# A change to a kernel

A Trainium2 kernel in raw Bass. Each change is traced through the code before it is run; then its result is given, and at the end why.

## The inputs

From the reference program:

~~~python
D_MODEL = 2048
BATCH = 1
SEQ = 256
DEPTH = 1
CHUNK = 64
Q_BLOCK = 128
PLE_DIM = 256
FOX_HEADS = 8
FOX_HEAD_DIM = D_MODEL // 16
GLA_HEADS = 4
GLA_KEY_DIM = D_MODEL // 16
GLA_VAL_DIM = D_MODEL // 8
GLA_GATE_RANK = 16
GLA_GATE_TAU = 16.0
D_FF = ((8 * D_MODEL // 3 + 255) // 256) * 256
EPS = 1e-6
FOX_W = FOX_HEADS * FOX_HEAD_DIM
GLA_KW = GLA_HEADS * GLA_KEY_DIM
GLA_VW = GLA_HEADS * GLA_VAL_DIM
IN_SPLITS = (FOX_W, FOX_W, FOX_W, FOX_HEADS, GLA_KW, GLA_KW, GLA_VW, GLA_VW, GLA_GATE_RANK)
D_IN = sum(IN_SPLITS)
kernel_name = "hybrid_fox_gla_macaron_ple"
_drawn_inputs = setup_inputs
def setup_inputs(seed: int = 0) -> dict:
    key = jax.random.key(seed)
    ks = iter(jax.random.split(key, 32))
    f32 = jnp.float32
    def w(shape, fan_in):
        return jax.random.normal(next(ks), (DEPTH,) + shape, f32) * (fan_in ** -0.5)
    def gain(shape):
        return 1.0 + 0.05 * jax.random.normal(next(ks), shape, f32)
    def bias(shape, mean=0.0, std=0.01):
        return mean + std * jax.random.normal(next(ks), shape, f32)
    return {
        "x": jax.random.normal(next(ks), (BATCH, SEQ, D_MODEL), f32),
        "p": jax.random.normal(next(ks), (DEPTH, BATCH, SEQ, PLE_DIM), f32),
        "ffn1_norm": gain((DEPTH, D_MODEL)),
        "ffn1_w_gate": w((D_MODEL, D_FF), D_MODEL),
        "ffn1_w_up": w((D_MODEL, D_FF), D_MODEL),
        "ffn1_w_down": w((D_FF, D_MODEL), D_FF),
        "mix_norm": gain((DEPTH, D_MODEL)),
        "w_in": w((D_MODEL, D_IN), D_MODEL),
        "fox_forget_bias": bias((DEPTH, FOX_HEADS), mean=3.0, std=0.1),
        "gla_gate_up": w((GLA_GATE_RANK, GLA_KW), GLA_GATE_RANK),
        "gla_gate_bias": bias((DEPTH, GLA_KW)),
        "gla_head_norm": gain((DEPTH, GLA_VAL_DIM)),
        "w_branch_fox": w((FOX_W, D_MODEL), FOX_W),
        "w_branch_gla": w((GLA_VW, D_MODEL), GLA_VW),
        "w_merge_gate": w((D_MODEL, 2 * D_MODEL), D_MODEL),
        "b_merge_gate": bias((DEPTH, 2 * D_MODEL)),
        "w_out": w((D_MODEL, D_MODEL), D_MODEL),
        "ffn2_norm": gain((DEPTH, D_MODEL)),
        "ffn2_w_gate": w((D_MODEL, D_FF), D_MODEL),
        "ffn2_w_up": w((D_MODEL, D_FF), D_MODEL),
        "ffn2_w_down": w((D_FF, D_MODEL), D_FF),
        "ple_norm": gain((DEPTH, D_MODEL)),
        "w_ple_proj": w((PLE_DIM, D_MODEL), PLE_DIM),
        "w_ple_gate": w((D_MODEL, D_MODEL), D_MODEL),
        "final_norm": gain((D_MODEL,)),
    }
def setup_inputs(seed=0):
    import zlib
    import numpy as np
    out = dict(_drawn_inputs(seed))
    spreads = {}
    factors = {'fox_forget_bias': 43.144,
     'gla_gate_bias': 8.0,
     'gla_head_norm': 4.05,
     'b_merge_gate': 8.0,
     'ffn2_norm': 3.282,
     'ple_norm': 143.998}
    for name, (base, spread) in spreads.items():
        noise = np.random.default_rng([zlib.crc32(name.encode()), seed]).standard_normal(out[name].shape)
        drawn = base * np.exp(spread * noise) if base else spread * noise
        out[name] = __import__('jax').numpy.asarray(drawn.astype(out[name].dtype))
    for name, factor in factors.items():
        out[name] = (out[name] * factor).astype(out[name].dtype)
    return out
~~~

## The kernel

This version passes the check below. Parts that the changes do not touch are left out, as marked.

~~~python
from collections import namedtuple
from contextlib import ExitStack
import numpy as np
import concourse.bass as bass
from concourse import mybir
P = 128
F32 = mybir.dt.float32
F32R = mybir.dt.float32r
ALU = mybir.AluOpType
ACT = mybir.ActivationFunctionType
AX_X = mybir.AxisListType.X
TOK = 256
TT = TOK // P
D = 2048
KD = D // P
# ... lines 16 to 27 left out
COLS = 512
BK = 2
RING = 4
NEG = -3.0e38
FQ, FK, FV, GQ, GK, GV, GR = 0, 8, 16, 24, 28, 32, 40
SLABS = 48
FLOG = 3 * HEADS * DH
GLA0 = FLOG + HEADS
GDOWN = GLA0 + 2 * GH * DK + 2 * GH * DV
# ... lines 37 to 42 stand in the diff
TALL = 5
HID = 16
NEXT_OF = {"ffn1": "project", "ffn2": "ple"}
FIRST = {"ffn1": 1, "ffn2": 0}
Pair = namedtuple("Pair", "kind part n units kt0")
def ffn_pairs():
    pairs, j = [], 0
    for part, ups in enumerate(PARTS):
        kt0 = 4 * sum(PARTS[:part])
        pairs += [Pair("up", part, j + n, UNITS, 4 * n) for n in range(ups)]
# ... lines 53 to 62 left out
Item = namedtuple("Item", "kind pair unit at quad quad_free raw raw_free raw_split raw_count trio trio_free trio_count step")
# ... lines 64 to 81 left out
def padded(n):
    return -(-n // RING) * RING
# ... lines 84 to 90 left out
def starts():
    block, group, b, g = {}, {}, 0, 0
    for name, (n, nb) in PHASES.items():
        block[name], group[name] = b, g
        b += n * nb if nb else padded(ffn_items(name)) + (FIRST_BLOCKS if name == "ffn1" else 0)
# ... lines 96 to 110 left out
def item_tables(block):
    counts, steps, stages, after = {"raw": [0] * TALL, "trio": [0] * US}, 0, {}, {}
    for name, first in FIRST.items():
        b0 = block[name] + (FIRST_BLOCKS if name == "ffn1" else 0)
# ... lines 115 to 121 left out
        for i in range(first, PAIRS):
            stage = []
            for kind, pair, u in stage_of(name, i):
                q = quads[at - b0]
                raw, r_free, r_split, r_count, trio, t_free, t_count, step = None, 0, 0, 0, None, 0, 0, 0
                if kind != "B":
                    raw = slots[slot]
# ... lines 129 to 149 left out
        after[block[NEXT_OF[name]]] = (raw_free[0:2], split_after)
    return stages, after
def build(nc, x, x_turned, all_gains, p, ffn1_up, ffn1_w_down, w_in,
# ... lines 153 to 155 left out
    BLOCK, GROUP, TURN, END = starts()
# ... lines 157 to 179 left out
    x_tm = x[0].rearrange("(t p) d -> p t d", p=P)
    out_tm = out[0].rearrange("(t p) d -> p t d", p=P)
    with ExitStack() as ctx:
        def sb(name, shape, dt=F32):
            return ctx.enter_context(nc.sbuf_tensor(name, shape, dt))
# ... lines 185 to 195 left out
        def sem(name):
            return ctx.enter_context(nc.semaphore(name))
# ... lines 198 to 200 left out
        x_hi, x_lo = x_both[:, 0:KD, :], x_both[:, KD:, :]
# ... lines 202 to 206 left out
        raw, raw_r = shared(("raw", [P, RING, BK, COLS], F32), ("raw_r", [P, RING, BK, COLS], F32R))
        w_lo, lo_raw = shared(("w_lo", [P, RING, BK, COLS], F32R), ("lo_raw", [P, RING, BK, COLS], F32))
        w_hi = sb("w_hi", [P, RING, BK, COLS], F32R)
# ... lines 210 to 215 left out
        minus_half = sb("minus_half", [P, 2])
# ... lines 217 to 222 left out
        merge_bias = in_room(0, 2 * COLS).rearrange("p (a c) -> p a c", a=2)
# ... lines 224 to 240 left out
        def hi_quad(name, q):
            return tiles_in(w_hi)[:, 4 * q:4 * q + 4, :] if q < 2 else more(name)[1][:, 4 * q - 4:4 * q, :]
        def tall(name, q, split):
            if q < 2:
                return tiles_in((raw, raw_r)[split])[:, 4 * q:4 * q + 4, :]
            if q < 4:
                return tiles_in((lo_raw, w_lo)[split])[:, 4 * q - 8:4 * q - 4, :]
            return more(name)[split][:, 0:4, :]
        def later_tiles(name, trio, split):
            if trio == 0:
                return (more(name)[split][:, 12:15, :],)
            if trio == 1:
                return ((room, room_r)[split][:, 8:11, :],)
            return (corner, corner_r)[split].rearrange("p (a c) -> p a c", a=2), more(name)[split][:, 15:16, :]
        def raw_parts(name, it):
            return later_tiles(name, it.trio, 0) if it.kind == "B" else (tall(name, it.raw, 0),)
        def lo_parts(name, it):
            return later_tiles(name, it.trio, 1) if it.kind == "B" else (tall(name, it.raw, 1),)
# ... lines 259 to 266 left out
        x_t = slab[:, SLABS - KD:, :, :].rearrange("p k t c -> p k (t c)")
# ... lines 268 to 270 left out
        thin_raw = thin_flat[:, 0:KD * THIN].rearrange("p (k c) -> p k c", k=KD)
# ... lines 272 to 278 left out
        acc = [ctx.enter_context(nc.psum_tensor(f"acc{i}", [P, COLS], F32)) for i in range(4)]
        turn_bank = [ctx.enter_context(nc.psum_tensor(f"turn{i}", [P, COLS], F32)) for i in range(2)]
        fox_bank = [ctx.enter_context(nc.psum_tensor(f"fox{i}", [P, COLS], F32)) for i in range(2)]
        x_banks, y_banks = acc, [*turn_bank, *fox_bank]
# ... lines 283 to 288 left out
        sums_made, sums_hi, sums_lo = sem("sums_made"), sem("sums_hi"), sem("sums_lo")
        raw_full = [sem(f"raw_full{i}") for i in range(RING)]
        hi_split = sem("hi_split")
        lo_split = sem("lo_split")
        multiplied = sem("multiplied")
        read_out = sem("read_out")
        turned = sem("turned")
# ... lines 296 to 302 stand in the diff
        ident_ready, consts = sem("ident_ready"), sem("consts")
        pool_chain = sem("pool_chain")
        silu_done = sem("silu_done")
        sumsq_done = sem("sumsq_done")
        meansq_done, rstd_done = sem("meansq_done"), sem("rstd_done")
        sigmoid_done = sem("sigmoid_done")
        dve_chain = sem("dve_chain")
# ... lines 310 to 332 left out
        ple_banks = {"acc0": acc[0:2], "acc2": acc[2:4], "fox": fox_bank}
        def chunk_rows(c):
            return slice((c % 2) * CHUNK, (c % 2) * CHUNK + CHUNK), c // 2
        block = ctx.enter_context(nc.Block())
        @block.sync
        def _(sp):
            def slot_free(blk):
                first = blk - blk % RING
                if first in AFTER:
                    sp.wait_ge(multiplied, AFTER[first][0][blk % RING // 2])
                else:
                    sp.wait_ge(lo_split, blk - RING + 1)
            def load(blk, src):
                if blk >= RING:
                    slot_free(blk)
                sp.dma_start(raw[:, blk % RING, :, :], src.rearrange("(k p) c -> p k c", p=P))\
                  .then_inc(raw_full[blk % RING], 32)
            def feed_forward(name, w_up, w_down):
                if name == "ffn1":
                    sp.dma_start(raw[:, 0, 0, :], w_up[0, 0, :, 0, :]).then_inc(first_raw, 16)
                    sp.dma_start(raw[:, 0, 1, :], w_up[0, 0, :, 2, :]).then_inc(raw_full[0], 32)
# ... lines 354 to 369 stand in the diff
                        if it.kind == "B":
                            continue
                        if it.raw_split > 0:
                            sp.wait_ge(lo_split, it.raw_split)
                        if it.raw_free > 0:
                            sp.wait_ge(multiplied, it.raw_free)
                        to = tall(name, it.raw, 0)
                        if pair.kind == "up":
                            source = w_up[pair.n, it.unit]
                            first, second = source[:, 0:2, :], source[:, 2:4, :]
                        else:
                            r = (pair.kt0 + BK * it.unit) * P
                            columns = slice(2 * COLS * pair.n, 2 * COLS * (pair.n + 1))
                            source = w_down[0, r:r + BK * P, columns].rearrange("(k p) c -> p k c", p=P)
                            first, second = [w_down[0, r + k * P:r + (k + 1) * P, columns]
                                             .rearrange("p (t c) -> p t c", t=2) for k in range(BK)]
                            if it.kind == "S":
                                to = to.rearrange("p (k t) c -> p k (t c)", k=BK)
                        if it.kind == "S":
                            sp.dma_start(to, source).then_inc(tall_full[it.raw], 16)
                        if it.kind == "A":
                            sp.dma_start(to[:, 0:3:2, :], first).then_inc(tall_full[it.raw], 16)
                            if it.trio_free > 0:
                                sp.wait_ge(multiplied, it.trio_free)
                            sp.dma_start(later_tiles(name, it.trio, 0)[0][:, 0:2, :], second).then_inc(trio_full[it.trio], 16)
            def plain(blk, w, row, col):
                load(blk, w[0, row:row + BK * P, col:col + COLS])
            feed_forward("ffn1", ffn1_up, ffn1_w_down)
            for g in range(12):
                col = COLS * g + (HEADS if g >= 6 else 0)
                for j in range(8):
                    plain(BLOCK["project"] + 8 * g + j, w_in, BK * P * j, col)
            for g in range(8):
                for j in range(8):
                    plain(BLOCK["merge"] + 8 * g + j, w_merge_gate, BK * P * j, COLS * g)
            for c in range(4):
                for n, w in enumerate((w_branch_fox, w_branch_gla)):
                    for j in range(4):
                        plain(BLOCK["branch"] + 8 * c + 4 * n + j, w, BK * P * j, COLS * c)
            for g in range(4):
                for j in range(8):
                    plain(BLOCK["out"] + 8 * g + j, w_out, BK * P * j, COLS * g)
            feed_forward("ffn2", ffn2_up, ffn2_w_down)
            for kind, c, first, _ in PLE_GROUPS:
                if kind == "E":
                    plain(BLOCK["ple"] + first, w_ple_proj, 0, COLS * c)
                else:
                    for j in range(8):
                        plain(BLOCK["ple"] + first + j, w_ple_gate, BK * P * j, COLS * c)
            for t in range(TT):
                for n in range(2):
                    for ready, c in ((out_ready_act, n), (out_ready_dve, 2 + n)):
                        sp.wait_ge(ready, 2 * t + n + 1)
                        columns = slice(COLS * c, COLS * (c + 1))
                        sp.dma_start(out_tm[:, t, columns], h[:, t, columns]).then_inc(stored, 16)
            sp.wait_ge(stored, 16 * 4 * TT)
        @block.gpsimd
        def _(pool):
            def select(ap, pattern, base, channel, fill, op=ALU.is_ge):
                nc.gpsimd.affine_select(out=ap, in_=ap, pattern=pattern, compare_op=op, fill=fill,
                                        base=base, channel_multiplier=channel).then_inc(pool_chain, 1)
            def root(n):
                pool.wait_ge(meansq_done, n + 1)
                nc.gpsimd.tensor_tensor(rstd[:], meansq[:], minus_half[:], ALU.pow).then_inc(rstd_done, 1)
            nc.gpsimd.memset(ident[:], 0.0).then_inc(pool_chain, 1)
            pool.wait_ge(pool_chain, 1)
            select(ident[:], [[-1, P]], 0, 1, 1.0, ALU.not_equal)
            pool.wait_ge(pool_chain, 2)
            nc.gpsimd.memset(minus_half[:], -0.5).then_inc(ident_ready, 1)
            root(0)
            pool.wait_ge(multiplied, BLOCK["project"])
            nc.gpsimd.memset(ones[:], 1.0).then_inc(pool_chain, 1)
            nc.gpsimd.memset(up_to[:], 1.0).then_inc(pool_chain, 1)
            nc.gpsimd.memset(later_in_chunk[:], 1.0).then_inc(pool_chain, 1)
            nc.gpsimd.memset(causal[:], 0.0).then_inc(pool_chain, 1)
            nc.gpsimd.memset(in_chunk[:], 1.0).then_inc(pool_chain, 1)
            pool.wait_ge(pool_chain, 7)
            select(up_to[:], [[1, P]], 0, -1, 0.0)
# ... lines 448 to 465 left out
            def load_bias(g):
                if g >= 2:
                    pool.wait_ge(read_out, GROUP["merge"] + g - 1)
                pool.dma_start(merge_bias[:, g % 2, :],
                               b_merge_gate[0:1, COLS * g:COLS * (g + 1)].to_broadcast([P, COLS]))\
# ... lines 471 to 507 left out
            last_part = next(i for i, pair in enumerate(PAIR) if pair.part == len(PARTS) - 1)
            pool.wait_ge(multiplied, STAGES["ffn2"][last_part][0].at)
            pool.dma_start(p_tm, p[0, 0].rearrange("(t p) c -> p t c", p=P)).then_inc(tail_full, 16)
            pool.wait_ge(multiplied, BLOCK["ple"])
# ... lines 512 to 518 left out
        def _(act):
# ... lines 520 to 524 left out
            def split(blk, slot, full):
                act.wait_ge(raw_full[slot], 32 * full)
                if not isinstance(blk, int) or blk >= RING:
                    act.wait_ge(multiplied, split_after(blk) if isinstance(blk, int) else blk - RING + 1)
                nc.scalar.activation(w_hi[:, slot, :, :], raw[:, slot, :, :], ACT.Copy).then_inc(hi_split, 1)
            def splits(blk, j0, j1, full=None):
                for j in range(j0, j1):
                    if full is None:
                        split(blk + j, (blk + j) % RING, filled(blk + j))
                    else:
                        split(blk + j, j % RING, full + j // RING)
            def turn_gained(t, hi, kt, gain):
                act.wait_ge(turned, t + 1 - TURNS["x"])
                for k in range(2):
                    last = nc.scalar.activation(hi[:, kt + k, :], turn_bank[t % 2][:, k * TOK:(k + 1) * TOK],
                                                ACT.Copy, scale=gains[:, gain + kt + k:gain + kt + k + 1])
                last.then_inc(turned_hi, 1)
            def turn_plain(t, bank, out_ap):
                act.wait_ge(turned, t + 1 - TURNS["x"])
                nc.scalar.activation(out_ap, turn_bank[bank][:, :].rearrange("p (k c) -> p k c", k=2), ACT.Copy)\
                    .then_inc(turned_hi, 1)
            def square_tile(c, t):
                made = nc.scalar.activation(scratch[:, t, :], h[:, t, COLS * c:COLS * (c + 1)], ACT.Square,
# ... lines 548 to 553 left out
            def silu(after, name, pair):
                act.wait_ge(multiplied, after)
# ... lines 556 to 558 left out
                for ct in range(2):
                    for t in range(TT):
                        last = nc.scalar.activation(scratch[:, t, ct * TOK:(ct + 1) * TOK], banks[2 * ct + t][:, 0:TOK], ACT.Silu,
                                                    scale=rstd[:, t:t + 1])
                    last.then_inc(silu_done, 1)
            def split_item(name, it):
                if it.kind == "S":
                    act.wait_ge(tall_full[it.raw], 16 * it.raw_count)
                if it.kind == "A":
                    act.wait_ge(steps_made, it.step)
                act.wait_ge(multiplied, it.quad_free)
# ... lines 570 to 575 left out
            def copy_parts(name, pair):
                last_shared = [it for it in STAGES[name][pair - 1 - FIRST[name]] if it.kind == "A"][-1]
                act.wait_ge(multiplied, last_shared.at + 1)
# ... lines 579 to 586 left out
            def split_sums(name, pair, u):
                n = sum_number(name, pair, u)
                act.wait_ge(sums_made, n + 1)
                nc.scalar.activation(sums_of(pair, u)[0], m1_copy.rearrange("p (s c) -> p s c", s=4), ACT.Copy).then_inc(sums_hi, 1)
                split_sums_so_far[0] = n + 1
            def turn_hidden(name, pair):
                for ct in range(2):
                    t = UP_TURN[name] + 2 * PAIR[pair].n + ct
                    act.wait_ge(turned, t + 1 - TURNS["x"])
                    kt, bank = PAIR[pair].kt0 + 2 * ct, banks_of(name, pair)[2 * ct][:, :].rearrange("p (k c) -> p k c", k=2)
                    if kt < BK * HS:
                        nc.scalar.activation(hid_full[:, kt // BK, :, :], bank, ACT.Copy)
                    nc.scalar.activation(slab_r[:, kt:kt + 2, :], bank, ACT.Copy).then_inc(turned_hi, 1)
            def feed_forward(name, normed, hi, gain, rows=None, p_turn=False):
                for n, stage in enumerate(STAGES[name]):
                    i = FIRST[name] + n
                    for k, it in enumerate(stage):
                        split_item(name, it)
                        if k == 0 and shared_units(name, i):
                            copy_parts(name, i)
                        if k == 1 and i > 0 and PAIR[i - 1].kind == "up":
                            if i == 1:
                                act.wait_ge(rstd_done, normed)
# ... lines 610 to 617 stand in the diff
                            split_sums(name, i + 2, 0)
                        if i in LAST_UP and k == 3:
                            split_sums(name, i + 1, 1)
                        if i == PAIRS - 1 and k == 3:
                            if p_turn:
                                turn_plain(TURN["p"], TURN["p"] % 2, p_hi)
                            turn_rows("down" + name[-1], 0, hi, gain)
                        if i == PAIRS - 1 and k == 5:
                            turn_rows("down" + name[-1], 1, hi, gain)
            def turn_rows(name, c, hi, gain):
# ... lines 628 to 630 left out
                for k in range(2):
                    turn_gained(TURN[name] + 2 * c + k, hi, 4 * c + 2 * k, gain)
            def x_part(kt):
                made = nc.scalar.activation(x_hi[:, kt, :], x_t[:, kt, :], ACT.Copy, scale=gains[:, kt:kt + 1])
                if kt % BK == BK - 1:
                    made.then_inc(turned_hi, 1)
                return made
            act.dma_start(x_t[:, 0:BK, :], x_turned[:, 0:BK, :]).then_inc(x_t_full[0], 16)
            act.dma_start(gains[:], all_gains).then_inc(gains_full, 16)
            act.wait_ge(warm_ready, 1)
            nc.scalar.activation(row_inv[:, 0:1], warm[:, 0:1], ACT.Copy)
            b = BLOCK["ffn1"]
            act.wait_ge(first_raw, 16)
            nc.scalar.activation(w_hi[:, 0, 0, :], raw[:, 0, 0, :], ACT.Copy).then_inc(first_hi, 1)
            act.wait_ge(gains_full, 16)
            act.wait_ge(x_t_full[0], 16)
            x_part(0).then_inc(first_hi, 1)
# ... lines 648 to 660 stand in the diff
                    if c > 0:
                        act.wait_ge(sumsq_done, c)
                square_tile(c, t)
            feed_forward("ffn1", 1, x_hi, KD)
            b, g0 = BLOCK["project"], GROUP["project"]
            def project_out(after, bank, slab0, func=ACT.Copy):
                act.wait_ge(multiplied, after)
                for t in range(TT):
                    last = nc.scalar.activation(slab[:, bass.ds(slab0, 4), t, :],
                                                acc[bank + t][:, :].rearrange("p (s c) -> p s c", s=4),
# ... lines 671 to 673 left out
            turn_rows("down1", 2, x_hi, KD)
            splits(b, 2, 6)
            turn_rows("down1", 3, x_hi, KD)
# ... lines 677 to 729 left out
            def fox_exponentials(head):
                act.wait_ge(fox_max, head + 1)
                for n, sl in enumerate((slice(0, P), slice(P, 3 * P))):
# ... lines 733 to 823 left out
            def ple_gate(c):
# ... lines 825 to 827 left out
                act.wait_ge(multiplied, BLOCK["ple"] + first + 8)
# ... lines 829 to 831 left out
            def ple_embedding(c):
                _, _, first, banks = next(x for x in PLE_GROUPS if x[:2] == ("E", c))
                act.wait_ge(multiplied, BLOCK["ple"] + first + 1)
# ... lines 835 to 885 left out
        def _(dve):
# ... lines 887 to 891 left out
            def split(blk, slot):
                dve.wait_ge(hi_split, blk + 1)
                nc.vector.tensor_tensor(w_lo[:, slot, :, :], raw[:, slot, :, :], w_hi[:, slot, :, :].bitcast(F32),
                                        ALU.subtract).then_inc(lo_split, 1)
            def splits(blk, j0, j1, slot0=None):
                for j in range(j0, j1):
                    split(blk + j, (blk + j) % RING if slot0 is None else (slot0 + j) % RING)
            def turn_gained(t, hi, lo, kt, gain):
                dve.wait_ge(turned_hi, t + 1)
# ... lines 901 to 905 left out
                last.then_inc(turned_lo, 1)
            def turn_plain(t, bank, hi_ap, lo_ap):
                dve.wait_ge(turned_hi, t + 1)
                nc.vector.tensor_tensor(lo_ap, turn_bank[bank][:, :].rearrange("p (k c) -> p k c", k=2),
                                        hi_ap.bitcast(F32), ALU.subtract).then_inc(turned_lo, 1)
# ... lines 911 to 925 left out
            def turn_hidden(name, pair):
                for ct in range(2):
                    t, kt = UP_TURN[name] + 2 * PAIR[pair].n + ct, PAIR[pair].kt0 + 2 * ct
                    dve.wait_ge(turned_hi, t + 1)
                    nc.vector.tensor_tensor(slab_r[:, HID + kt:HID + kt + 2, :],
                                            banks_of(name, pair)[2 * ct][:, :].rearrange("p (k c) -> p k c", k=2),
                                            slab_r[:, kt:kt + 2, :].bitcast(F32), ALU.subtract).then_inc(turned_lo, 1)
            def split_item(name, it):
# ... lines 934 to 939 left out
                last.then_inc(lo_split, item_counts(name, it))
            def make_steps(name, it):
                dve.wait_ge(tall_full[it.raw], 16 * it.raw_count)
                dve.wait_ge(trio_full[it.trio], 16 * it.trio_count)
                q, later = tall(name, it.raw, 0), later_tiles(name, it.trio, 0)
# ... lines 945 to 959 left out
            def make_sums(name, pair, u, hi=None, lo=None):
                if last_added[0] > 0:
                    dve.wait_ge(combined, last_added[0])
                if PAIR[pair].kind == "down":
                    first_up = sum(PARTS[:PAIR[pair].part])
                    dve.wait_ge(turned_lo, UP_TURN[name] + 2 * first_up + u + 1)
                if PAIR[pair].kind == "up":
                    full, kts = m5_copy.rearrange("p (k c) -> p k c", k=2), slice(BK * u, BK * (u + 1))
                    after_own(nc.vector.tensor_tensor(full, hi[:, kts, :].bitcast(F32), lo[:, kts, :].bitcast(F32), ALU.add))
                else:
                    full = hid_full[:, u, :, :]
                to = m1_copy.rearrange("p (s c) -> p s c", s=4)
                a11, a21, a12, a22 = full[:, 0, 0:P], full[:, 0, P:], full[:, 1, 0:P], full[:, 1, P:]
                nc.vector.tensor_tensor(to[:, 2, :], a11, a21, ALU.subtract)
                after_own(nc.vector.tensor_tensor(to[:, 0, :], a21, a22, ALU.add))
                after_own(nc.vector.tensor_tensor(to[:, 1, :], to[:, 0, :], a11, ALU.subtract))
                nc.vector.tensor_tensor(to[:, 3, :], a12, to[:, 1, :], ALU.subtract).then_inc(sums_made, 1)
                dve.wait_ge(sums_made, sum_number(name, pair, u) + 1)
            def split_sums(name, pair, u):
                n = sum_number(name, pair, u)
                dve.wait_ge(sums_hi, n + 1)
                to_hi, to_lo = sums_of(pair, u)
                nc.vector.tensor_tensor(to_lo, m1_copy.rearrange("p (s c) -> p s c", s=4), to_hi.bitcast(F32),
                                        ALU.subtract).then_inc(sums_lo, 1)
                dve.wait_ge(sums_lo, n + 1)
            def add_rows(c, banks, factor):
                for t in range(TT):
                    rows = h[:, t, COLS * c:COLS * (c + 1)]
# ... lines 988 to 990 left out
            def rows_out(c, after, factor):
                dve.wait_ge(multiplied, after)
                add_rows(c, acc[2 * (c % 2):2 * (c % 2) + 2], factor)
            def turn_rows(name, c, hi, lo, gain):
                for k in range(2):
                    turn_gained(TURN[name] + 2 * c + k, hi, lo, 4 * c + 2 * k, gain)
            def feed_forward(name, hi, lo, next_hi, next_lo, gain, first_rows=None, later_rows=None, p_turn=False):
                for n, stage in enumerate(STAGES[name]):
                    i = FIRST[name] + n
                    for k, it in enumerate(stage):
# ... lines 1001 to 1006 left out
                            combine(name, i)
                        if k == 1 and i > 0 and PAIR[i - 1].kind == "up":
                            hidden_out(name, i - 1)
                        if k == 1 and i > 0 and PAIR[i - 1].kind == "down":
                            dve.wait_ge(multiplied, stage[0].at)
                            for ct in range(2):
# ... lines 1013 to 1022 stand in the diff
                            make_sums(name, i + 2, 0)
                        if i + 1 in LAST_UP and k == sum_made_at(i) + 1:
                            split_sums(name, i + 2, 0)
                        if i in LAST_UP and k == 2:
                            make_sums(name, i + 1, 1)
                        if i in LAST_UP and k == 3:
                            split_sums(name, i + 1, 1)
# ... lines 1030 to 1037 left out
            def x_part(kt):
                return nc.vector.scalar_tensor_tensor(out=x_lo[:, kt, :], in0=x_t[:, kt, :], scalar=gains[:, kt:kt + 1],
                                                      in1=x_hi[:, kt, :].bitcast(F32), op0=ALU.mult, op1=ALU.subtract)
            nc.vector.memset(warm, 0.0).then_inc(warm_ready, 1)
            b = BLOCK["ffn1"]
            dve.wait_ge(first_hi, 1)
            nc.vector.tensor_tensor(w_lo[:, 0, 0, :], raw[:, 0, 0, :], w_hi[:, 0, 0, :].bitcast(F32), ALU.subtract)\
                .then_inc(first_lo, 1)
            dve.wait_ge(first_hi, 2)
            x_part(0).then_inc(first_lo, 1)
            dve.wait_ge(hi_split, 1)
            nc.vector.tensor_tensor(w_lo[:, 0, 1, :], raw[:, 0, 1, :], w_hi[:, 0, 1, :].bitcast(F32), ALU.subtract)\
# ... lines 1050 to 1061 stand in the diff
            splits(b, 0, 2)
            turn_rows("down1", 2, x_hi, x_lo, KD)
            rows_out(3, b, 0.5)
            splits(b, 2, 6)
            turn_rows("down1", 3, x_hi, x_lo, KD)
            mean_square(1)
# ... lines 1068 to 1073 left out
            fox_columns = slice(THIN_FOX, THIN_FOX + HEADS)
            fox_lo = slice(P // 2 + THIN_FOX, P // 2 + THIN_FOX + HEADS)
# ... lines 1076 to 1114 left out
            def merge_out(g, after):
                dve.wait_ge(multiplied, after)
                dve.wait_ge(bias_full[g % 2], 16 * (g // 2 + 1))
                for t in range(TT):
                    last = nc.vector.scalar_tensor_tensor(
                        out=gates[:, g, t, :], in0=acc[2 * (g % 2) + t][:, :], scalar=rstd[:, t:t + 1],
# ... lines 1121 to 1196 left out
            def branch_a_out(c, after):
                dve.wait_ge(multiplied, after)
# ... lines 1199 to 1202 left out
            def branch_b_out(c, after):
                dve.wait_ge(multiplied, after)
# ... lines 1205 to 1256 left out
            def ple_out(c):
                dve.wait_ge(embedded, c + 1)
                columns = slice(COLS * c, COLS * (c + 1))
# ... lines 1260 to 1280 left out
            for t in range(TT):
# ... lines 1282 to 1286 left out
                nc.vector.tensor_tensor(embedding[:, 3, t, :], rows, final_gain[:, 3 * COLS:], ALU.mult).then_inc(gained, 1)
# ... lines 1288 to 1296 left out
        def _(pe):
            def blocks(blk, bank, hi, lo, j0, j1, nb, slot0=None, tiles=None, banks=None):
                for j in range(j0, j1):
                    slot = (blk + j) % RING if slot0 is None else (slot0 + j) % RING
                    if tiles:
                        tiles(j)
                    pe.wait_ge(lo_split, blk + j + 1)
                    for k in range(BK):
                        kt = BK * j + k
                        for t in range(TT):
                            tok = slice(t * P, (t + 1) * P)
                            to = (banks or acc[bank:bank + TT])[t][:, :]
                            nc.tensor.matmul(to, hi(kt)[:, tok], w_hi[:, slot, k, :], start=kt == 0, stop=False)
                            nc.tensor.matmul(to, hi(kt)[:, tok], w_lo[:, slot, k, :], start=False, stop=False)
                            last = nc.tensor.matmul(to, lo(kt)[:, tok], w_hi[:, slot, k, :], start=False,
                                                    stop=kt == BK * nb - 1)
                    last.then_inc(multiplied, 1)
# ... lines 1314 to 1317 left out
            def turn(t, bank, tile):
                if not isinstance(t, int) or t >= 2:
                    pe.wait_ge(turned_lo, t - 1)
# ... lines 1321 to 1339 left out
            def product(to, x, x_rest, w, w_rest, start, stop, primed):
                nc.tensor.matmul(to, x, w, start=start, stop=False, skip_group_check=primed)
                nc.tensor.matmul(to, x, w_rest, start=False, stop=False, skip_group_check=primed)
                return nc.tensor.matmul(to, x_rest, w, start=False, stop=stop, skip_group_check=primed)
            def plain_part(name, it, ct, hi, lo, primed):
                banks, whole, rest = banks_of(name, it.pair), hi_quad(name, it.quad), lo_parts(name, it)[0]
                for k in range(BK):
                    for t in range(TT):
                        tok, kt = slice(t * P, (t + 1) * P), BK * it.unit + k
# ... lines 1349 to 1352 left out
            def shared_products(name, it, hi, lo):
                banks, whole = banks_of(name, it.pair), hi_quad(name, it.quad)
                rest = [part[:, n, :] for part in lo_parts(name, it) for n in range(part.shape[1])]
                first, second = BK * it.unit, BK * it.unit + 1
                t0, t1 = slice(0, P), slice(P, TOK)
                sum_hi, sum_lo = sums_of(it.pair, it.unit)
                if it.kind == "A":
                    of_tokens = ((hi(first)[:, t0], lo(first)[:, t0], 0), (sum_hi[:, 0, :], sum_lo[:, 0, :], 2),
                                 (sum_hi[:, 2, :], sum_lo[:, 2, :], 1), (sum_hi[:, 1, :], sum_lo[:, 1, :], 3))
                    begin, end = it.unit == 0, it.unit == shared_units(name, it.pair) - 1
                else:
                    of_tokens = ((hi(second)[:, t0], lo(second)[:, t0], 0), (sum_hi[:, 3, :], sum_lo[:, 3, :], 2),
                                 (hi(second)[:, t1], lo(second)[:, t1], 1))
                    begin, end = False, False
                for n, (x, x_rest, bank) in enumerate(of_tokens):
                    last = product(banks[bank][:, :], x, x_rest, whole[:, n, :], rest[n], begin, end, it.kind == "B")
                return last
            def tiles_of(first_turn):
                return lambda j: pe.wait_ge(turned_lo, first_turn + j + 1)
            hidden_of = of(slab_r, slab_r, 0, HID)
            def feed_forward(name, x_pair, first_rows=None, p_turn=False):
                down_turn = "down" + name[-1]
                for n, stage in enumerate(STAGES[name]):
# ... lines 1376 to 1380 left out
                    for k, it in enumerate(stage):
                        operand = x_pair if PAIR[it.pair].kind == "up" else hidden_of
                        pe.wait_ge(lo_split, it.at + 1)
                        if it.kind == "A":
                            if it.unit == 0 and i > 0:
                                pe.wait_ge(read_out, GROUP[name] + 2 * i)
                                if hidden_turned:
                                    pe.wait_ge(turned_lo, hidden_turned)
                            pe.wait_ge(sums_lo, sum_number(name, it.pair, it.unit) + 1)
                            shared_products(name, it, *operand).then_inc(multiplied, 1)
                        if it.kind == "B":
                            shared_products(name, it, *operand).then_inc(multiplied, 1)
                        if it.kind == "S":
                            if PAIR[i].kind == "down" and hidden_turned and it.unit >= PAIR[i].units - 2:
                                pe.wait_ge(turned_lo, hidden_turned)
                            if i == PAIRS - 1 and k == len(stage) - 2:
                                continue
                            if i == PAIRS - 1 and k == len(stage) - 1:
# ... lines 1399 to 1401 left out
                                plain_part(name, before_last, 1, *operand, primed).then_inc(multiplied, 1)
                                plain_part(name, it, 1, *operand, primed).then_inc(multiplied, item_counts(name, it))
                                continue
                            for ct in range(2):
                                if name == "ffn2" and n == 0 and k == 0:
                                    pe.wait_ge(read_out, GROUP[name] - 1 + ct)
                                if name == "ffn2" and n == 0 and ct == 0:
                                    pe.wait_ge(turned_lo, TURN["out"] + it.unit + 1)
                                last = plain_part(name, it, ct, *operand, primed)
                            last.then_inc(multiplied, 1)
# ... lines 1412 to 1415 left out
                        if i == PAIRS - 1 and k == 1:
                            if p_turn:
                                pe.wait_ge(read_out, ROWS[down_turn] + 1)
                                pe.wait_ge(tail_full, 16)
                                turn(TURN["p"], TURN["p"] % 2, lambda k, tok: p_tm[:, tok, k * P:(k + 1) * P])
                            turn_rows(down_turn, 0)
                        if i == PAIRS - 1 and k == 3:
                            turn_rows(down_turn, 1)
                turn_rows(down_turn, 2)
            x_of = of(x_hi, x_lo)
            def first_tiles(kt, hi, w):
                for t in range(TT):
                    made = nc.tensor.matmul(acc[t][:, :], hi[:, kt, t * P:(t + 1) * P], w[:, 0, kt, :],
                                            start=kt == 0 and hi is x_hi and w is w_hi, stop=False)
                return made
            pe.wait_ge(warm_ready, 1)
            for n in range(4):
                nc.tensor.matmul(acc[3][:, 0:TOK], warm[:, 0:P], warm[:, 0:TOK], start=True, stop=True)
            pe.wait_ge(first_hi, 2)
            first_tiles(0, x_hi, w_hi)
            pe.wait_ge(first_lo, 1)
            first_tiles(0, x_hi, w_lo)
            pe.wait_ge(first_lo, 2)
            first_tiles(0, x_lo, w_hi)
            pe.wait_ge(hi_split, 1)
            pe.wait_ge(turned_hi, 1)
            first_tiles(1, x_hi, w_hi)
            pe.wait_ge(lo_split, 1)
# ... lines 1444 to 1452 stand in the diff
                start = BLOCK[phase]
                tiles = tiles_of(TURN[name])
                bank_free(GROUP[phase])
                blocks(start, 0, *hi_lo, 0, 2, 8, tiles=tiles)
                turn_rows(name, 3)
                blocks(start, 0, *hi_lo, 2, 8, 8, tiles=tiles)
            after_rows("down1", "project", x_of)
            with pe.Fori(0, 4) as i:
                for s in range(2):
                    bank_free(g0 + s + 1 + 2 * i)
                    blocks(b + 8 * (s + 1) + 16 * i, 2 * ((s + 1) % 2), *x_of, 0, 8, 8, 0)
            start = b + 8 * 9
            bank_free(g0 + 9)
            blocks(start, 2, *x_of, 0, 1, 8)
            pe.wait_ge(thin_lo_done, 1)
            for kt in range(KD):
                to = fox_bank[0][:, 0:TOK]
                nc.tensor.matmul(to, thin_w[:, kt, :], x_hi[:, kt, :], start=kt == 0, stop=False)
                last = nc.tensor.matmul(to, thin_w[:, kt, :], x_lo[:, kt, :], start=False, stop=kt == KD - 1)
            last.then_inc(thin_mult, 1)
            blocks(start, 2, *x_of, 1, 4, 8)
# ... lines 1474 to 1479 left out
            blocks(start, 2, *x_of, 4, 8, 8)
            start += 8
            bank_free(g0 + 10)
            blocks(start, 0, *x_of, 0, 1, 8)
# ... lines 1484 to 1487 left out
            blocks(start, 0, *x_of, 1, 4, 8)
# ... lines 1489 to 1498 left out
            blocks(start, 0, *x_of, 4, 8, 8)
            start += 8
            bank_free(g0 + 11)
            blocks(start, 2, *x_of, 0, 2, 8)
# ... lines 1503 to 1512 left out
            blocks(start, 2, *x_of, 2, 8, 8)
            def fox_turn(head):
# ... lines 1515 to 1519 left out
                for n, s in enumerate((FQ + head, FK + head)):
# ... lines 1521 to 1610 left out
            for c in range(4):
                start = b + 8 * c
                bank_free(g0 + 2 * c)
                tiles = (lambda j: pe.wait_ge(fox_y_lo, 2 * j + 2)) if c == 0 else None
# ... lines 1615 to 1624 left out
                tiles = (lambda j: pe.wait_ge(gla_y_lo, 2 if j < 2 else 4)) if c == 0 else None
                blocks(start + 4, 2, *gla_of, 0, 4, 4, tiles=tiles)
            b, g0o = BLOCK["out"], GROUP["out"]
            for c in range(4):
                start, bank = b + 8 * c, 2 * (c % 2)
                bank_free(g0o + c)
                tiles = tiles_of(TURN["branch"]) if c == 0 else None
# ... lines 1632 to 1641 left out
            for kind, c, first, banks in PLE_GROUPS:
                start, at = BLOCK["ple"] + first, ple_banks[banks]
                if kind == "E":
                    if c == 0:
                        pe.wait_ge(turned_lo, TURN["p"] + 1)
# ... lines 1647 to 1659 left out
            for t in range(TT):
                tok = slice(t * P, (t + 1) * P)
                for blk in range(END - RING, END):
                    pe.wait_ge(lo_split, blk + 1)
# ... lines 1664 to 1701 left out
~~~

## The check

Each version is built for the chip and then run in the instruction-level simulator with its race detector on. The run must end, and the outputs must be finite and agree with the reference within bounds. A version can fail by a data race, a semaphore race, a deadlock, NaN or inf, wrong values, a read of memory that it has not written, or a refusal by the build. The simulator fills memory that was never written with NaN and refuses most reads of bytes that still belong to an earlier tile.

## Change 1, to the kernel above

~~~diff
--- before.py
+++ after.py
@@ -37,6 +37,7 @@
 THIN = HEADS + RANK
 THIN_FOX = 32
 FIRST_BLOCKS = 16
+X_CHUNKS = ((0, 1), (1, 2), (2, 3), (3, 4), (4, 6), (6, 8))
 UNITS = KD // BK
 US, HS = 3, 2
 QUADS = 4
@@ -296,7 +297,7 @@
         turned_hi = sem("turned_hi")
         turned_lo = sem("turned_lo")
         x_full = [sem(f"x_full{i}") for i in range(4)]
-        x_t_full = [sem(f"x_t_full{i}") for i in range(RING + 1)]
+        x_t_full = [sem(f"x_t_full{i}") for i in range(len(X_CHUNKS))]
         gains_full = sem("gains_full")
         first_raw, first_hi, first_lo = sem("first_raw"), sem("first_hi"), sem("first_lo")
         warm_ready = sem("warm_ready")
@@ -354,16 +355,16 @@
                     for j in range(1, FIRST_BLOCKS):
                         if j >= RING:
                             slot_free(j)
-                        sp.dma_start(raw[:, j % RING, :, :], w_up[0, j % UNITS, :, j // UNITS::2, :])\
+                        sp.dma_start(raw[:, j % RING, :, :], w_up[0, j // 2, :, j % 2::2, :])\
                           .then_inc(raw_full[j % RING], 32)
-                        if j < RING:
-                            sp.dma_start(x_t[:, BK * j:BK * (j + 1), :], x_turned[:, BK * j:BK * (j + 1), :])\
-                              .then_inc(x_t_full[j], 16)
-                        if j == RING - 1:
-                            sp.dma_start(x_t[:, KD // 2:, :], x_turned[:, KD // 2:, :]).then_inc(x_t_full[RING], 16)
-                        if 5 <= j < 9:
-                            columns = slice(COLS * (j - 5), COLS * (j - 4))
-                            sp.dma_start(h[:, :, columns], x_tm[:, :, columns]).then_inc(x_full[j - 5], 16)
+                        if j % 2 == 1 and j // 2 + 1 < len(X_CHUNKS):
+                            chunk = j // 2 + 1
+                            kts = slice(BK * X_CHUNKS[chunk][0], BK * X_CHUNKS[chunk][1])
+                            sp.dma_start(x_t[:, kts, :], x_turned[:, kts, :]).then_inc(x_t_full[chunk], 16)
+                        if j % 2 == 0 and 6 <= j < 14:
+                            c = (j - 6) // 2
+                            columns = slice(COLS * c, COLS * (c + 1))
+                            sp.dma_start(h[:, :, columns], x_tm[:, :, columns]).then_inc(x_full[c], 16)
                 for stage in STAGES[name]:
                     for it in stage:
                         pair = PAIR[it.pair]
@@ -610,8 +611,8 @@
                             silu(stage[0].at, name, i - 1)
                         if k == 1 and n == 0 and rows:
                             rows()
-                        if n == 0 and 2 <= k <= 4:
-                            split_sums(name, i + 1, k - 2)
+                        if n == 0 and 3 <= k <= 5:
+                            split_sums(name, i + 1, k - 3)
                         if k == turned_at(stage) and i > 0 and PAIR[i - 1].kind == "up":
                             turn_hidden(name, i - 1)
                         if i + 1 in LAST_UP and k == sum_made_at(i) + 1:
@@ -648,13 +649,16 @@
             act.wait_ge(raw_full[0], 32)
             nc.scalar.activation(w_hi[:, 0, 1, :], raw[:, 0, 1, :], ACT.Copy).then_inc(hi_split, 1)
             x_part(1)
-            for j in range(1, 8):
+            for j in range(1, FIRST_BLOCKS):
                 split(b + j, j % RING, j // RING + 1)
-                act.wait_ge(x_t_full[min(j, RING)], 16)
-                x_part(2 * j)
-                x_part(2 * j + 1)
-            for j in range(8, FIRST_BLOCKS):
-                split(b + j, j % RING, j // RING + 1)
+                if j % 2 == 0:
+                    unit = j // 2
+                    chunk = next(n for n, (u0, u1) in enumerate(X_CHUNKS) if u0 <= unit < u1)
+                    act.wait_ge(x_t_full[chunk], 16)
+                    x_part(BK * unit)
+                    x_part(BK * unit + 1)
+                if j < 8:
+                    continue
                 c, t = (j - 8) // 2, j % 2
                 if t == 0:
                     act.wait_ge(x_full[c], 16)
@@ -1013,10 +1017,10 @@
                                 add_rows(2 * PAIR[i - 1].n + ct, banks_of(name, i - 1)[2 * ct:2 * ct + 2], 0.5)
                         if k == 1 and n == 0 and later_rows:
                             later_rows()
+                        if n == 0 and 3 <= k <= 5:
+                            split_sums(name, i + 1, k - 3)
                         if n == 0 and 2 <= k <= 4:
-                            split_sums(name, i + 1, k - 2)
-                        if n == 0 and 1 <= k <= 3:
-                            make_sums(name, i + 1, k - 1, hi, lo)
+                            make_sums(name, i + 1, k - 2, hi, lo)
                         if k == turned_at(stage) and i > 0 and PAIR[i - 1].kind == "up":
                             turn_hidden(name, i - 1)
                         if i + 1 in LAST_UP and k == sum_made_at(i):
@@ -1050,12 +1054,13 @@
                 .then_inc(lo_split, 1)
             dve.wait_ge(turned_hi, 1)
             x_part(1).then_inc(turned_lo, 1)
-            for j in range(1, 8):
+            for j in range(1, FIRST_BLOCKS):
                 split(b + j, j % RING)
-                dve.wait_ge(turned_hi, j + 1)
-                x_part(2 * j)
-                x_part(2 * j + 1).then_inc(turned_lo, 1)
-            splits(b, 8, FIRST_BLOCKS)
+                if j % 2 == 0:
+                    unit = j // 2
+                    dve.wait_ge(turned_hi, unit + 1)
+                    x_part(BK * unit)
+                    x_part(BK * unit + 1).then_inc(turned_lo, 1)
             mean_square(0)
             feed_forward("ffn1", x_hi, x_lo, x_hi, x_lo, KD)
             b = BLOCK["project"]
@@ -1444,9 +1449,17 @@
             first_tiles(1, x_hi, w_lo)
             pe.wait_ge(turned_lo, 1)
             first_tiles(1, x_lo, w_hi).then_inc(multiplied, 1)
-            blocks(0, 0, *x_of, 1, 8, 8, tiles=tiles_of(0))
+            for j in range(1, FIRST_BLOCKS):
+                unit, ct = j // 2, j % 2
+                pe.wait_ge(turned_lo, unit + 1)
+                pe.wait_ge(lo_split, j + 1)
+                for k in range(BK):
+                    for t in range(TT):
+                        tok, kt = slice(t * P, (t + 1) * P), BK * unit + k
+                        last = product(acc[2 * ct + t][:, :], x_hi[:, kt, tok], x_lo[:, kt, tok], w_hi[:, j % RING, k, :],
+                                       w_lo[:, j % RING, k, :], kt == 0, kt == KD - 1, False)
+                last.then_inc(multiplied, 1)
             pe.wait_ge(ident_ready, 1)
-            blocks(8, 2, *x_of, 0, 8, 8)
             feed_forward("ffn1", x_of)
             b, g0 = BLOCK["project"], GROUP["project"]
             def after_rows(name, phase, hi_lo):
~~~

### Trace

1. The hunks in order.
 - A new constant `X_CHUNKS` has six unit ranges covering 0 to 8.
 - `x_t_full` grows from 5 to 6 semaphores.
 - The sync queue fetches the sixteen first blocks as (unit j//2, half j%2). It spreads the `x_t` chunks over odd j and the four `h` column loads over j = 6, 8, 10, 12.
 - ScalarE moves `split_sums` from k 2..4 to 3..5 in the first stage.
 - ScalarE's first-block loop runs `x_part` at even j, with squares still from j = 8.
 - VectorE moves `split_sums` to k 3..5 and `make_sums` to k 2..4.
 - VectorE's first-block loop interleaves `x_part` at even j.
 - TensorE replaces two `blocks` calls with one loop that alternates bank pairs `acc[0:2]` and `acc[2:4]`.

2. Weight indexing. Block 0 was loaded from `w_up[0, 0, :, 0, :]` and `w_up[0, 0, :, 2, :]`: unit 0, half 0, K rows 0 and 1.
 - j=1 is `w_up[0, 0, :, 1::2, :]`: unit 0, half 1.
 - j=8 is unit 4, half 0, and j=15 is unit 7, half 1.
 - TensorE uses `unit, ct = j // 2, j % 2`, kt = 2·unit + k, bank `acc[2 * ct + t]`.
 Loader and consumer agree on all sixteen. `x_hi[:, kt, tok]` with kt up to 15 stays inside KD = 16.

3. Are the `x_t` chunks all loaded, each once? ScalarE's own queue loads units 0:1 on `x_t_full[0]`. On sync, j=1 gives chunk 1 (unit 1), j=3 chunk 2, j=5 chunk 3, j=7 chunk 4 (units 4, 5), j=9 chunk 5 (units 6, 7). At j=11, chunk 6 fails `< len(X_CHUNKS)`. Tiles 0 to 15 are covered, each semaphore receives one 16, and `x_t_full[chunk]` is waited at 16. Units 5 and 7 wait again on an already met count.

4. Could sync and ScalarE wait on each other? Sync at j ≥ 4 waits `lo_split >= j - 3`. ScalarE needs chunk c at j = 2c for c up to 4.
 - Chunk 1, for j=2, is issued at sync j=1 with no wait.
 - Chunk 3, for j=6, is issued after j=5's wait, lo_split 2.
 - Chunk 4, for j=8, is issued after lo_split 4.
 - Chunk 5, for j=12, is issued after lo_split 6.
 Each count is reached by blocks before the waiting one. `h` column c is issued at j = 6 + 2c, after lo_split 3 + 2c, and wanted by ScalarE at j = 8 + 2c. No cycle.

5. ScalarE and VectorE. ScalarE at j=2: `split`, then `x_part(2)`, `x_part(3)`; the odd one raises `turned_hi` to 2. VectorE after `split(2)` waits `turned_hi >= 2`, writes `x_lo`, and raises `turned_lo` to 2. At j=14 unit 7 takes both to 8, the same totals as eight turns gave before, so later `t + 1` counts still hold.
 `w_lo` slot reuse: VectorE `split(4)` waits `hi_split >= 5`. ScalarE makes that after its `multiplied` wait; the offset for a static block is in `split_after`, whose body is left out. Since `multiplied` still rises once per block in the same j order, its meaning does not move.

6. TensorE order. j=1 waits `turned_lo >= 1` (x_part(1) of VectorE) and `lo_split >= 2`. j=2 waits `turned_lo >= 2`, which VectorE raises after `split(2)`. `split(2)` needs ScalarE's block 2, which needs no multiplied count because 2 < RING. j=4 waits turned_lo 3, which needs ScalarE's `split(4)`, which needs an early block's product. j=15 waits turned_lo 8. No wait looks forward.

7. PSUM flags. Does interleaving open two groups in one bank? Each `acc` is [P, 512] fp32, 2 KiB, a whole bank. Half 0 opens in `first_tiles(0, x_hi, w_hi)` with start; half 1 opens at j=1, kt=0, in `acc[2]` and `acc[3]`. In `product` only the first of three matmuls carries start. The Trainium skill says a first_mm clears bits over its own bank and written quadrants only, so the alternating groups do not disturb each other. `acc[3]` held warm-up products; j=1's start overwrites them, in TensorE order. Stops fall at j=14 and j=15. `product` is defined earlier in the same function, with seven positional arguments matching plus `False` for primed.

8. Removed waits: `blocks(..., tiles=tiles_of(0))` waited `turned_lo >= j+1` and `lo_split`; both reappear per unit. `pe.wait_ge(ident_ready, 1)` moves behind the loop, still before `feed_forward`, where the turns use ident.

9. ScalarE squares. `if j < 8: continue` leaves j = 8..15 with c = 0..3 and t = 0, 1, as before. `sumsq_done` is raised on lines left out, but the order of square calls is unchanged, and VectorE's `mean_square(0)` still follows all sixteen splits.

10. `x_t` lifetime. VectorE now reads `x_t` until j=14, where it finished at j=7. Who might overwrite slabs 32..47 meanwhile? `turn_hidden` writes slabs 0..31 of `slab_r` (HID + 16 at most) and, on ScalarE, `hid_full`, whose definition is left out. The sync stage loads go to `raw`, `lo_raw`, `more(name)`, `room` and `corner`. After j=15's wait, lo_split 12, only x_parts through unit 5 are implied. If `more("ffn1")` lay over `x_t` and its first load came without a further wait, that would race. Its definition and the first `raw_split` values are left out, so nothing printed shows the overlap. Likewise `scratch`: at j=8 in the passing version VectorE could still be reading the last units, so at least those units were not under it.

11. Shifted sums. VectorE at k=2 makes u0; at k=3 splits u0, then makes u1; at k=4 splits u1, makes u2; at k=5 splits u2. The split stands above the make in the text, so the single `m1_copy` is read before being rewritten. ScalarE at k=3..5 waits `sums_made >= n + 1`, raised by VectorE at k=2..4, and VectorE's split at k=3 waits `sums_hi`. Matched.
 Does another make fall between? `make_sums(name, i + 2, 0)` at `sum_made_at(i)` applies only if i + 1 is in LAST_UP. With i=1, that needs the first part to have three up pairs and k = 4 or less. PARTS and `sum_made_at` are left out. At k=5 or later the textual order still splits u2 first.

12. Does a later sum starve TensorE? A items of pair 2 wait `sums_lo`. ScalarE reaching k=5 needs `quad_free` counts that lag by the four quads, so items around k=1. u2's A item would have to stand that early to close a cycle, and a pair of eight plain units leads the stage. Stage length must exceed 5; pair 1 alone has UNITS = 8.

13. Weighing. Indices, counts, banks and waits of the first sixteen blocks close on printed lines. What remains is aliasing of `x_t` and sum timing on lines left out. The riskiest new access is VectorE's late `x_part` feeding TensorE, closed by `pe.wait_ge(turned_lo, unit + 1)`. The forecast is a pass, with a data race on `x_t` as the leading alternative.

Verdict before the run: it passes the check (chance of passing: 80 in 100).

### Result

The version failed with a data race.

~~~text
RaceCondition: Single-core race (core 0)
READ(minus_half) without proper synchronization with prior op WRITE(minus_half) which is Pool instruction #8, but this READ is only synchronized with Pool instructions through #7.
Prior Instruction I-1305 :  PL Memset wait:S[pool_chain]>=2 out=[dt.float32@minus_half_set:[[2, 128], [1, 2]]] mode=Const constant=3204448256  update:S[ident_ready]++1
Current Instruction I-1307 :  PL TensorTensor wait:S[meansq_done]>=1 out=[dt.float32@rstd_set:[[2, 128], [1, 2]]] in=[dt.float32@meansq_set:[[2, 128], [1, 2]], dt.float32@minus_half_set:[[2, 128], [1, 2]]] op=AluOpType.pow  update:S[rstd_done]++1
~~~

## Trying a fix

The message says that I-1307, the Pool `tensor_tensor` in `root(0)`, reads `minus_half` without being ordered after I-1305, the Pool memset that is instruction #8; the read is ordered only through #7. I-1307 waits only `meansq_done >= 1`, while the memset announces itself on `ident_ready`. Before the change, TensorE waited `ident_ready` ahead of `blocks(8, 2, ...)`. The products of blocks 8 to 15 then raised `multiplied`, on which ScalarE's last splits (likely from `split(12)`) and so its squares and `meansq_done` depended. The change put `pe.wait_ge(ident_ready, 1)` after block 15, and the mean square needs no product behind it. A repair must order the read after the memset. A wait on Pool itself does so directly, whatever TensorE's order; the printed turns still follow TensorE's own wait.

~~~diff
--- before.py
+++ after.py
@@ -438,4 +438,5 @@
             pool.wait_ge(pool_chain, 2)
             nc.gpsimd.memset(minus_half[:], -0.5).then_inc(ident_ready, 1)
+            pool.wait_ge(ident_ready, 1)
             root(0)
             pool.wait_ge(multiplied, BLOCK["project"])
~~~

Pool now waits for its own memset's completion before `root(0)`, so the read of `minus_half` is ordered, and later roots follow on the same queue. The memset depends only on earlier Pool work, so the wait closes no cycle, and it changes no count. The remaining risk is a second fault hidden by the first: the late reads of `x_t`, or the shifted sums, whose stage order rests on left-out lines. A pass is likelier. Chance of passing: 80 in 100.

The patched version passed the check.

The run confirms that the reported race is gone and that no second fault stood behind it in the simulator; the patched version was not run on a chip. The patch cures the reported race: Pool waits for its own memset's increment before `root(0)`, and every line of change 1 stays. The alternatives over `x_t` and the shifted sums did not show. Where the earlier order began, "likely from `split(12)`", rests on the left-out body of `split_after`; the lines that lead from the squares to `meansq_done` are left out too.

## Why change 1 failed

The rule comes from the message: a Pool read must be ordered after the prior Pool write by a wait or an explicit drain, and Pool's program order does not count. Before the change, block 12's split, which overwrites block 8's `w_hi` slot, likely carried that wait: it must wait for `multiplied` of at least 12 - 4 + 1 = 9.

On a chip, likely only the checker objects: the skill's GPSIMD page places the hazard in partitions that a different core wrote. Both operands are whole 128-partition tensors, so each core reads what it wrote. Not run.

The trace in hindsight. Step 8 missed the fault with a sentence that is true as far as it goes: "`pe.wait_ge(ident_ready, 1)` moves behind the loop, still before `feed_forward`, where the turns use ident." It assumed that `ident_ready` guards only `ident`. Asking which wait on `ident_ready` stands upstream of `meansq_done` would have led from TensorE's wait to `multiplied` 9, block 12's split and `mean_square(0)`.

Step 5 shares the miss. It says that the meaning of `multiplied` "does not move". The count per block is unchanged, but its ninth increment no longer implies `ident_ready`. Step 13's claim that the waits of the first sixteen blocks "close on printed lines" is false for the same reason, and step 5 had itself noted that the body of `split_after` is left out.

No step visited the Pool body. Step 10's `x_t` alternative and step 12's starvation question touch code that the patched version keeps, and that version passed the check.

To carry over. When a wait moves later on one engine, list every write its semaphore's increment completes, and check whether a later access to those bytes, on another engine or on the writer's own, was ordered only through counts raised after that wait.
